# A change to a kernel

A Trainium2 kernel in Tile. Each change is traced through the code before it is run; then its result is given, and at the end why.

## The reference

~~~python
import jax, jax.numpy as jnp
from jax import lax
import numpy as np
D_MODEL = 1024
BATCH = 1
SEQ = 1024
DEPTH = 1
CHUNK = 64
RET_HEADS = 4
RET_QK_DIM = 256
RET_V_DIM = 256
RET_QK = RET_HEADS * RET_QK_DIM
RET_V = RET_HEADS * RET_V_DIM
POOL_WINDOWS = (2, 4, 8, 16)
POOL_GROUPS = 4
POOL_GROUP_DIM = 256
POOL_WIDTH = POOL_GROUPS * POOL_GROUP_DIM
N_BRANCH = 2
IN_WIDTH = 2 * RET_QK + 2 * RET_V + POOL_WIDTH + N_BRANCH * D_MODEL
D_FF = 2816
ROPE_BASE = 10000.0
NORM_EPS = 1e-6
FFN_RES_WEIGHT = 0.5
kernel_name = "hybrid_retention_pool_macaron"
def rmsnorm(x, g):
    xf = x.astype(jnp.float32)
    y = xf * lax.rsqrt(jnp.mean(xf * xf, axis=-1, keepdims=True) + NORM_EPS)
    return (y * g.astype(jnp.float32)).astype(x.dtype)
def swiglu_ffn(x, w_in, w_out):
    gate, up = jnp.split(x @ w_in, 2, axis=-1)
    return (jax.nn.silu(gate) * up) @ w_out
def rotary(x):
    s, d = x.shape[1], x.shape[-1]
    half = d // 2
    inv_freq = ROPE_BASE ** (-jnp.arange(half, dtype=jnp.float32) / half)
    ang = jnp.arange(s, dtype=jnp.float32)[:, None] * inv_freq[None, :]
    cos = jnp.cos(ang)[None, :, None, :].astype(x.dtype)
    sin = jnp.sin(ang)[None, :, None, :].astype(x.dtype)
    x1, x2 = x[..., :half], x[..., half:]
    return jnp.concatenate([x1 * cos - x2 * sin, x1 * sin + x2 * cos], axis=-1)
def retention(q, k, v):
    b, s, h, dk = q.shape
    dv = v.shape[-1]
    nc = s // CHUNK
    log_gamma = jnp.log(1.0 - 2.0 ** (-5.0 - jnp.arange(h, dtype=jnp.float32)))
    idx = jnp.arange(CHUNK, dtype=jnp.float32)
    inner_decay = jnp.exp(log_gamma[:, None, None] * jnp.abs(idx[:, None] - idx[None, :]))
    q_decay = jnp.exp(log_gamma[None, :] * (idx[:, None] + 1.0))
    k_decay = jnp.exp(log_gamma[None, :] * (CHUNK - 1.0 - idx[:, None]))
    chunk_decay = jnp.exp(log_gamma * CHUNK)
    qc = q.reshape(b, nc, CHUNK, h, dk)
    kc = k.reshape(b, nc, CHUNK, h, dk)
    vc = v.reshape(b, nc, CHUNK, h, dv)
    scores = jnp.einsum("bnchd,bnshd->bnhcs", qc, kc) * inner_decay[None, None]
    inner = jnp.einsum("bnhcs,bnshe->bnche", scores, vc)
    def step(state, inp):
        q_i, k_i, v_i = inp
        cross = jnp.einsum("bchd,bhde->bche", q_i * q_decay[None, :, :, None], state)
        new_state = state * chunk_decay[None, :, None, None] + jnp.einsum(
            "bchd,bche->bhde", k_i * k_decay[None, :, :, None], v_i)
        return new_state, cross
    state0 = jnp.zeros((b, h, dk, dv), jnp.float32)
    xs = (qc.transpose(1, 0, 2, 3, 4), kc.transpose(1, 0, 2, 3, 4), vc.transpose(1, 0, 2, 3, 4))
    _, cross = lax.scan(step, state0, xs)
    out = inner + cross.transpose(1, 0, 2, 3, 4)
    return out.reshape(b, s, h, dv)
def multiscale_pool(p, w_group, scale):
    b, s, _ = p.shape
    pf = p.astype(jnp.float32).reshape(b, s, POOL_GROUPS, POOL_GROUP_DIM)
    cs = jnp.concatenate([jnp.zeros((b, 1, POOL_GROUPS, POOL_GROUP_DIM), jnp.float32),
                          jnp.cumsum(pf, axis=1)], axis=1)
    t = jnp.arange(s, dtype=jnp.float32)
    outs = []
    for g, w in enumerate(POOL_WINDOWS):
        cs_g = cs[:, :, g]
        shifted = jnp.pad(cs_g[:, : s + 1 - w], ((0, 0), (w - 1, 0), (0, 0)))
        count = jnp.minimum(t + 1.0, float(w))[None, :, None]
        outs.append((cs_g[:, 1:] - shifted) / count - pf[:, :, g])
    pooled = jnp.stack(outs, axis=2)
    mixed = jnp.einsum("bsgc,gcd->bsgd", pooled, w_group.astype(jnp.float32))
    return (mixed.reshape(b, s, POOL_WIDTH) * scale.astype(jnp.float32)).astype(p.dtype)
def setup_inputs(seed: int = 0) -> dict:
    key = jax.random.key(seed)
    ks = jax.random.split(key, 20)
    f32 = jnp.float32
    def nrm(k, shape, fan_in):
        return jax.random.normal(k, shape, f32) * (fan_in ** -0.5)
    def gain(k, shape):
        return 1.0 + 0.02 * jax.random.normal(k, shape, f32)
    return {
        "x": jax.random.normal(ks[0], (BATCH, SEQ, D_MODEL), f32),
        "norm_ffn1": gain(ks[1], (DEPTH, D_MODEL)),
        "ffn1_w_in": nrm(ks[2], (DEPTH, D_MODEL, 2 * D_FF), D_MODEL),
        "ffn1_w_out": nrm(ks[3], (DEPTH, D_FF, D_MODEL), D_FF),
        "norm_mix": gain(ks[4], (DEPTH, D_MODEL)),
        "w_in": nrm(ks[5], (DEPTH, D_MODEL, IN_WIDTH), D_MODEL),
        "gate_bias": 0.02 * jax.random.normal(ks[6], (DEPTH, N_BRANCH, D_MODEL), f32),
        "pool_w": nrm(ks[7], (DEPTH, POOL_GROUPS, POOL_GROUP_DIM, POOL_GROUP_DIM), POOL_GROUP_DIM),
        "pool_scale": gain(ks[8], (DEPTH, POOL_WIDTH)),
        "w_ret_up": nrm(ks[9], (DEPTH, RET_V, D_MODEL), RET_V),
        "w_pool_up": nrm(ks[10], (DEPTH, POOL_WIDTH, D_MODEL), POOL_WIDTH),
        "w_out": nrm(ks[11], (DEPTH, D_MODEL, D_MODEL), D_MODEL),
        "norm_ffn2": gain(ks[12], (DEPTH, D_MODEL)),
        "ffn2_w_in": nrm(ks[13], (DEPTH, D_MODEL, 2 * D_FF), D_MODEL),
        "ffn2_w_out": nrm(ks[14], (DEPTH, D_FF, D_MODEL), D_FF),
        "norm_final": gain(ks[15], (D_MODEL,)),
    }
def reference(x, norm_ffn1, ffn1_w_in, ffn1_w_out, norm_mix, w_in, gate_bias, pool_w,
              pool_scale, w_ret_up, w_pool_up, w_out, norm_ffn2, ffn2_w_in, ffn2_w_out,
              norm_final):
    b, s, _ = x.shape
    split_points = [RET_QK, 2 * RET_QK, 2 * RET_QK + RET_V, 2 * RET_QK + 2 * RET_V,
                    2 * RET_QK + 2 * RET_V + POOL_WIDTH]
    h = x
    for l in range(DEPTH):
        h = h + FFN_RES_WEIGHT * swiglu_ffn(rmsnorm(h, norm_ffn1[l]), ffn1_w_in[l], ffn1_w_out[l])
        u = rmsnorm(h, norm_mix[l])
        proj = u @ w_in[l]
        q, k, v, g_ret, p, gates = jnp.split(proj, split_points, axis=-1)
        q = rotary(q.reshape(b, s, RET_HEADS, RET_QK_DIM))
        k = rotary(k.reshape(b, s, RET_HEADS, RET_QK_DIM)) * (RET_QK_DIM ** -0.5)
        v = v.reshape(b, s, RET_HEADS, RET_V_DIM)
        ret = retention(q.astype(jnp.float32), k.astype(jnp.float32), v.astype(jnp.float32))
        ret = ret * lax.rsqrt(jnp.mean(ret * ret, axis=-1, keepdims=True) + NORM_EPS)
        ret = ret.reshape(b, s, RET_V).astype(proj.dtype) * jax.nn.silu(g_ret)
        pool_out = multiscale_pool(p, pool_w[l], pool_scale[l])
        gate = jax.nn.sigmoid(gates.reshape(b, s, N_BRANCH, D_MODEL) + gate_bias[l])
        merged = gate[:, :, 0] * (ret @ w_ret_up[l]) + gate[:, :, 1] * (pool_out @ w_pool_up[l])
        h = h + merged @ w_out[l]
        h = h + FFN_RES_WEIGHT * swiglu_ffn(rmsnorm(h, norm_ffn2[l]), ffn2_w_in[l], ffn2_w_out[l])
    return rmsnorm(h, norm_final)
_drawn_inputs = setup_inputs
def setup_inputs(seed=0):
    import zlib
    import numpy as np
    out = dict(_drawn_inputs(seed))
    spreads = {}
    factors = {'norm_ffn1': 5.562,
     'norm_mix': 3.919,
     'gate_bias': 8.0,
     'pool_scale': 20.9,
     'norm_ffn2': 21.38,
     'norm_final': 8.187}
    for name, (base, spread) in spreads.items():
        noise = np.random.default_rng([zlib.crc32(name.encode()), seed]).standard_normal(out[name].shape)
        drawn = base * np.exp(spread * noise) if base else spread * noise
        out[name] = __import__('jax').numpy.asarray(drawn.astype(out[name].dtype))
    for name, factor in factors.items():
        out[name] = (out[name] * factor).astype(out[name].dtype)
    return out
~~~

## The kernel

This version passes the check below. Parts that the changes do not touch are left out, as marked.

~~~python
from collections import deque
from contextlib import ExitStack, nullcontext
from itertools import chain
import numpy as np
import concourse.bass as bass
from concourse import mybir
from concourse._compat import with_exitstack
F32 = mybir.dt.float32
F32R = mybir.dt.float32r
BF16 = mybir.dt.bfloat16
AF = mybir.ActivationFunctionType
ALU = mybir.AluOpType
ADD, SUB, MUL = ALU.add, ALU.subtract, ALU.mult
P = 128
S = 1024
D = 1024
KT = D // P
H = S // 2
# ... lines 19 to 25 left out
V_FFN1, V_MIX, V_FFN2, V_FINAL, V_SCALE, V_B0, V_B1, V_ONE = (i * KT for i in range(8))
# ... lines 27 to 36 left out
class Flow:
    def __init__(self):
        self.back, self.rate = deque(), 2
    def run(self, steps):
        ahead = deque()
        for step in chain(steps, [None] * LOOK):
# ... lines 43 to 45 left out
            if len(ahead) > LOOK:
                done = ahead.popleft()
# ... lines 48 to 54 left out
    def until(self, ready):
        while not ready():
            self.back.popleft()()
    def add(self, *work):
        self.back.extend(work)
@with_exitstack
def block_kernel(ctx: ExitStack, tc, x, x_tok, vecs, f1_in, f1_out, w_in, w_v, pool_w, w_ret, w_pool, w_o,
# ... lines 62 to 64 left out
    tt = nc.vector.tensor_tensor
    stt = nc.vector.scalar_tensor_tensor
    act = nc.scalar.activation
    copy = nc.scalar.copy
    soon = tc.high_priority
    flow = Flow()
# ... lines 71 to 73 left out
    dr = ctx.enter_context(tc.tile_pool(name="dr", bufs=1, space=bass.MemoryType.DRAM))
# ... lines 75 to 77 left out
        return sb.tile([P, 2, H], F32R, tag="tl", bufs=N_TL, name=name)
    def wt(name):
        return sb.tile([P, 2, 8, P], F32R, tag="wt", bufs=N_WT, name=name)
    def raw(name):
        return sb.tile([P, S], F32, tag="raw", bufs=N_RAW, name=name)
    def tl(name):
        return sb.tile([P, S], F32, tag="tl", bufs=N_TL, name=name)
    def t4(name):
        return sb.tile([P, S], F32, tag="t4", bufs=N_T4, name=name)
# ... lines 87 to 92 left out
    def load(dst, src):
        nc.sync.dma_start(dst, src)
    def spill(name, n, width=S):
        return [dr.tile([P, width], F32, tag=f"{name}{i}", name=f"{name}{i}") for i in range(n)]
    def half(t, j):
        return t[:, j * H : (j + 1) * H]
# ... lines 99 to 104 left out
        act(hi, src, AF.Copy, scale=by)
        stt(lo, src, by, hi.bitcast(F32), MUL, SUB)
    def operand(src, name):
        m = mv(name)
        split(m[:, 0], m[:, 1], src)
        return m
    def weights(src, name):
        w = wt(name)
        n = src.shape[-1] // P
        split(flat(w, 0, n), flat(w, 1, n), src)
        return w
    def mm3(dst, w, m, start, stop):
        mm(dst, w[0], m[0], start=start, stop=False, skip_group_check=True)
        mm(dst, w[0], m[1], start=False, stop=False, skip_group_check=True)
        mm(dst, w[1], m[0], start=False, stop=stop, skip_group_check=True)
# ... lines 120 to 195 left out
    class Next(Norm):
        def __init__(self, name, gain, keep=None, within=2):
# ... lines 198 to 202 left out
        def quarter(self, mt, tokens, src):
            self.tiles[mt, tokens.start // H] = src
            if self.keep is not None:
                load(self.keep[mt][:, tokens], src)
            self.square(mt, tokens, src)
        def put(self, n, i, src, by=None):
            m = mv(f"{self.name}{n}{i}")
            if by is None:
                split(m[:, 0], m[:, 1], src)
            else:
                split_scaled(m[:, 0], m[:, 1], src, by)
            self.M[n, i] = m
        def g(self, mt, v=None):
            v = vec if v is None else v
            return v[:, self.gain + mt : self.gain + mt + 1]
        def r11(self, i):
            self.put("R11", i, self.tiles[i, 0], self.g(i))
        def r12(self, i):
            self.put("R12", i, self.tiles[i, 1], self.g(i))
        def r22(self, i):
            R22 = self.tiles[i + 4, 1]
            act(R22, R22, AF.Copy, scale=self.g(i + 4))
        def t2(self, i):
            R11, R12, R22 = self.tiles[i, 0], self.tiles[i, 1], self.tiles[i + 4, 1]
            t1 = self.t1s[i] = c2(f"{self.name}t1{i}")
            tt(t1, R12, R11, SUB)
            stt(R11, t1, self.g(i, neg), R22, MUL, ADD)
            self.put("T2", i, R11)
        def t1(self, i):
            self.put("T1", i, self.t1s.pop(i), self.g(i))
        def t3(self, i):
            R12, R22 = self.tiles[i, 1], self.tiles[i + 4, 1]
            stt(R12, R12, self.g(i, neg), R22, MUL, ADD)
            self.put("T3", i, R12)
        def r21(self, i):
            self.put("R21", i, self.tiles[i + 4, 0], self.g(i + 4))
        def p22(self, i):
            self.put("R22", i, self.tiles[i + 4, 1])
        def inner(self, n):
            near, far = slice(0, HD), slice(HD, H)
            R = [self.M["R22", i] for i in range(4)]
            at = {"x11": (0, near), "x12": (0, far), "x21": (2, near), "x22": (2, far), "t3": (0, far)}
            form = lambda x: [(R[at[x][0] + z], at[x][1]) for z in range(2)]
            def less(d, a, b):
                tt(d, a[0], b[0], SUB)
                q = c2(f"{self.name}less{len(self.raws)}")[:, :HD]
                tt(q, a[1], b[1], SUB)
                tt(d, d, q, ADD)
            def less_whole(d, a, t):
                tt(d, a[0], t, SUB)
                tt(d, d, a[1], ADD)
# ... lines 254 to 260 left out
            name, make = (("t1", lambda d, z: less(d, part("x12", z), part("x11", z))),
                          ("t2", lambda d, z: less_whole(d, part("x22", z), self.raws["t1"][:, halves[z]])),
                          ("t4", lambda d, z: less_whole(d, part("x21", z), self.raws["t2"][:, halves[z]])),
                          ("t3", lambda d, z: less(d, part("x22", z), part("x12", z))))[n]
# ... lines 265 to 267 left out
            if name == "t3":
                for z, (m, sl) in enumerate(form("t3")):
                    split(*parts(m, sl), t[:, halves[z]])
                self.M["in", "t3"] = form("t3")
# ... lines 272 to 275 left out
        def t4_(self, i):
            R21, T2 = self.tiles[i + 4, 0], self.tiles[i, 0]
            stt(R21, R21, self.g(i + 4), T2, MUL, SUB)
            self.put("T4", i, R21)
        def work(self, *steps):
            for f in steps:
                for i in range(4):
                    flow.add(lambda f=f, i=i: f(i))
        def stats(self, sums=None):
            def go():
                r = inverse_root(sums if sums is not None else token_sums(self.ssq, range(8), self.name), D, self.name)
                self.r_tok = r
                rb = t4(f"{self.name}rb")
                spread_by_dma(r, self.name, rb)
                self.rb = rb
            flow.add(go)
        def operand(self, n, i):
            flow.until(lambda: (n, i) in self.M)
            return self.M[n, i]
        def rms(self):
            flow.until(lambda: self.rb is not None)
# ... lines 297 to 303 stand in the diff
        def fresh(n):
            return raw(f"{tag}{n}")[:, :width]
        def blocks():
            needs = {0: ("L11",), 1: ("L21", "L22"), 2: ("L21", "L22"), 3: ("L21", "L22"), 4: ("L12",), 5: ("L12",), 6: ("L22",)}
            for name in dict.fromkeys(name for n in order for name in needs[n]):
                t[name] = fresh(name)
                load(t[name], src[("L11", "L21", "L22", "L12").index(name)])
        def sums():
            if "S1" in t:
                return
            t["S1"] = fresh("S1")
            tt(t["S1"], t["L21"], t["L22"], ADD)
            t["S3"] = t.pop("L21")
            tt(t["S3"], t["L11"], t["S3"], SUB)
        def s2():
            if "S2" not in t:
                t["S2"] = t.pop("L11")
                tt(t["S2"], t["S1"], t["S2"], SUB)
        def s4():
            s2()
            t["S4"] = t["S2"]
# ... lines 325 to 330 stand in the diff
                    s2()
                t["w", n] = weights(t[n], f"{tag}w{n}")
            return go
        def prod(z, dst, w, m, start, stop):
            for i in range(4):
                mm3(G[z][dst], parts(t["w", w], 4 * z + i), parts(nx.operand(m, i)), start and i == 0, stop and i == 3)
        def u(z, n):
            G[z][n] = c2(f"{outs[z][0]}{n}")
            return G[z][n]
        def b1(z):
            g, name = G[z], outs[z][0]
            g["a"] = bank(f"{name}a")
            prod(z, "a", "L11", "R11", True, False)
            g["b"] = sum_bank(f"{name}b")
            with soon():
                copy(g["b"], g["a"])
        def b6(z):
            prod(z, "b", "S2", "T2", False, False)
            with soon():
                copy(u(z, "v"), G[z]["b"])
        def fourth(z):
            if "b5" in G[z] and "p7" in G[z]:
                with soon():
                    outs[z][1]((1, 1), G[z]["b"], G[z]["p7"])
        def b5(z):
            prod(z, "b", "S1", "T1", False, False)
            G[z]["b5"] = True
            fourth(z)
        def b7(z):
            G[z]["e"] = bank(f"{outs[z][0]}e")
            prod(z, "e", "S3", "T3", True, False)
            with soon():
                copy(u(z, "p7"), G[z]["e"])
            fourth(z)
        def b2(z):
            prod(z, "a", "L12", "R21", False, True)
            with soon():
                outs[z][1]((0, 0), G[z]["a"], None)
        def second(z, extra=None):
            with soon():
                outs[z][1]((0, 1), G[z]["b"], extra)
            ended(z)
        def b3(z):
            prod(z, "b", "S4", "R22", False, True)
            second(z)
        def b4(z):
            prod(z, "e", "L22", "T4", False, True)
            with soon():
                outs[z][1]((1, 0), G[z]["e"], G[z]["v"])
            ended(z)
        def ended(z):
            G[z]["ends"] = G[z].get("ends", 0) + 1
            if G[z]["ends"] == 2:
                outs[z][2]()
        near, far = slice(0, HD), slice(HD, H)
        def prep_inner():
            s4()
            a = t["S4"]
            o = t["L12"] if ("w", "L12") in t else fresh("in")
            a0, a1, b0, b1 = (a[:, n * HD : (n + 1) * HD] for n in range(4))
            d0, d1, e0, e1 = (o[:, n * HD : (n + 1) * HD] for n in range(4))
            tt(d0, b0, b1, ADD)
            tt(d1, d0, a0, SUB)
            tt(e0, a0, b0, SUB)
            tt(e1, a1, d1, SUB)
            wa, wo = weights(a, f"{tag}wS4"), weights(o, f"{tag}win")
            t["in"] = {"p1": (wa, 0), "p2": (wa, 2), "p4": (wa, 6), "p5": (wo, 0), "p6": (wo, 2), "p7": (wo, 4),
                       "p3": (wo, 6)}
        def small(dst, n, x, start):
            w, k = t["in"][n]
            flow.until(lambda: ("in", x) in nx.M)
            for z, (m, at) in enumerate(nx.M["in", x]):
                mm3(dst, parts(w, k + z), parts(m, at), start and z == 0, z == 1)
        def body_inner():
            x, y = bank(f"{tag}x")[:, near], bank(f"{tag}y")[:, near]
            ea, eb = c2(f"{tag}ea"), c2(f"{tag}eb")
            A, B = G[0]["b"], G[1]["b"]
            small(x, "p1", "x11", True)
            with soon():
                copy(ea[:, near], x)
            small(A[:, near], "p2", "x21", False)
            small(y, "p5", "t1", True)
            small(x, "p6", "t2", False)
            with soon():
                copy(ea[:, far], x)
                tt(ea[:, far], y, ea[:, far], ADD)
            small(A[:, far], "p3", "x22", False)
            small(B[:, near], "p4", "t4", False)
            second(0, ea)
            small(x, "p7", "t3", False)
            with soon():
                copy(eb[:, near], x)
                tt(eb[:, far], y, eb[:, near], ADD)
            second(1, eb)
# ... lines 425 to 430 stand in the diff
              steps(prep("S3", sums), b7), steps(prep("L12"), b2), None, steps(prep("L22"), b4)]
        by[5] = [(prep_inner, body_inner)] if inner else steps(prep("S4", s4), b3)
        return by
    def in_turn(nx, made, first=range(7), middle=(0, 3, 1, 4, 2, 5, 6), final=(0, 1, 3, 2, 5, 4, 6), apart=0):
        made = list(made)
        for k, p in enumerate(made):
            order = first if k == 0 else final if p is made[-1] else middle
            by = p(order, 0 < nx.within <= k)
            late = apart if p is made[-1] else 0
            for z, n in enumerate(order[: 7 - late]):
                if (k + 1, z) == (nx.within, 1):
                    flow.add(*(lambda i=i: nx.inner(i) for i in range(3)))
                yield from by[n]
                if (k + 1, n) == (nx.within, 5):
                    yield none, lambda: flow.add(lambda: nx.inner(3))
            for z in range(2):
                for n in order[7 - late :]:
                    yield by[n][z]
    def plain(M, nk, src, name, evac):
        t = {}
        for q in range(0, nk, 4):
            def prep(q=q):
                if q == 0:
                    r = raw(f"{name}raw")
                    load(r[:, : nk * P], src)
                    t["w"] = weights(r[:, : nk * P], f"{name}w")
            def body(q=q):
                if q == 0:
                    t["dst"] = [bank(f"{name}d{j}") for j in range(2)]
                for i in range(4):
                    w = parts(t["w"], q + i)
                    m = [parts(M(q + i)[j]) for j in range(2)]
                    first, final = q + i == 0, q + i == nk - 1
                    for j in range(2):
                        mm(t["dst"][j], w[0], m[j][0], start=first, stop=False)
                        mm(t["dst"][j], w[0], m[j][1], start=False, stop=False)
                    for j in range(2):
                        mm(t["dst"][j], w[1], m[j][0], start=False, stop=final)
                if q + 4 == nk:
                    evac(t["dst"])
            yield prep, body
    def ffn_in(nx, w, ops, name, start=None):
        R, T, B, T4 = ops
        hid = {}
        def group(g):
            gate_up = []
            def evac(which, in0, in1):
                if not gate_up:
                    new = tl if start and g == 0 else t4
                    gate_up.extend((new(f"{name}g{g}"), new(f"{name}u{g}")))
                tile, j = which
                dst = half(gate_up[tile], j)
                if in1 is not None:
                    tt(dst, in0, in1, ADD)
                elif tile == 0 and nx.rb is not None:
                    tt(dst, in0, half(nx.rb, j), MUL)
                    return
                else:
                    copy(dst, in0)
                if tile == 0:
                    flow.add(lambda: tt(dst, dst, half(nx.rms(), j), MUL))
            def end():
                gate, up = gate_up
                def swish():
                    act(gate, gate, AF.Silu)
                flow.add(lambda: tt(up, up, nx.rms(), MUL), swish, lambda: tt(up, gate, up, MUL))
# ... lines 497 to 502 left out
                def w1():
                    e["n"], e["m"] = t4(f"{name}n{k}"), c2(f"{name}m{k}")
                    tt(half(e["n"], 0), R12, R11, SUB)
                    tt(half(e["n"], 1), R22, R12, SUB)
                    load(B[k], e["n"])
                def w2():
                    tt(R12, R22, half(e["n"], 0), SUB)
                    load(R[k], lo)
                    load(T[k], hi)
                def w3():
                    tt(e["m"], R21, R12, SUB)
# ... lines 514 to 517 left out
        done = ops_done.setdefault(name, set())
# ... lines 519 to 527 left out
    def plain_group(nx, blocks, name, evac, end):
        t, w = {}, {}
        def step(o, i, j):
            def prep():
                if j == 0:
                    if i == 0:
                        w[o] = wt(f"{name}w{o}")
                    split(flat(w[o], 0, 4, 4 * i), flat(w[o], 1, 4, 4 * i), blocks[2 * o + i])
# ... lines 536 to 548 left out
    def ffn_out(ops, ready, w, res, name, sink, end, final=None):
        R, T, B, T4 = ops
        t, acc = {}, {}
        S1, S2, S3 = {}, {}, {}
# ... lines 553 to 559 left out
        def block(n, k):
            r = raw(f"{name}L{n}{k}")[:, : wide(k)]
            load(r.rearrange("p (k c) -> p k c", c=H), w[n, k : min(k + 2, FH)].rearrange("k p c -> p k c"))
            return r
# ... lines 564 to 578 left out
        def of(t, k):
            return half(t, k % 2)
        def w2(k):
            L12 = block(3, k)
# ... lines 583 to 594 left out
        def p6(k):
            L11, L21, L22 = (of(b, k) for b in t["x"])
            s1, s2, s3 = (of(s[k - k % 2], k) for s in (S1, S2, S3))
# ... lines 598 to 615 left out
        def step(n, f, k, where, start, after):
            o = {}
            def prep():
                o["w"], X = f(k)
                o["m"] = operand(X, f"{name}{n}m{k}")
# ... lines 621 to 635 left out
        def quarter(mt, j):
            return at(mt, slice(j * H, (j + 1) * H))
# ... lines 638 to 646 left out
        def onto(mt, j, where, i, last=True):
# ... lines 648 to 682 left out
        flow.rate = 1
# ... lines 684 to 686 left out
        flow.rate = 2
# ... lines 688 to 699 left out
        def near(k):
            def prep():
                l = both("L22", k, lambda z: w[2, z])
                r = both("T4", k, lambda z: T4[z])
                L[k], X[k] = (operand(v, f"{name}p4{n}{k}") for v, n in ((l, "w"), (r, "m")))
# ... lines 705 to 740 left out
    first = Next("n1", V_FFN1, within=3)
# ... lines 742 to 745 left out
        for mt in mts:
# ... lines 747 to 764 left out
        flow.add(lambda t=t: x_square(t))
    first.stats(x_sums)
    ops1 = spill("r", FH), spill("t", FH), spill("b", FH), spill("m", FH, H)
    h1, h2 = spill("h1", KT), spill("h2", KT)
    qs, ks, vs, gs, pooled = (spill(n, KT) for n in ("q", "k", "v", "g", "p"))
    gates = spill("gt", 2 * KT)
    pm, ret = spill("pm", KT), spill("ret", KT)
# ... lines 772 to 794 left out
    def project(kind, n):
        name = f"{kind}{n}"
        pair = []
        scaled = kind in "gpt"
        def evac(which, in0, in1):
            if not pair:
                pair.extend((t4(f"{name}A"), t4(f"{name}B")))
            tile, j = which
            dst = half(pair[tile], j)
            if in1 is None:
                if scaled:
                    tt(dst, in0, half(mix.rms(), j), MUL)
                else:
                    copy(dst, in0)
                return
            tt(dst, in0, in1, ADD)
            if scaled:
                tt(dst, dst, half(mix.rms(), j), MUL)
# ... lines 813 to 829 left out
        def keep(dst):
            for i, z in enumerate(pair):
                load(dst[2 * n + i], z)
            stored.add(name)
# ... lines 834 to 838 left out
        def gate(i):
            z, mt = pair[i], 2 * n + i
            act(z, z, AF.Sigmoid, bias=vec[:, V_B0 + mt : V_B0 + mt + 1])
            load(gates[mt], z)
            if i:
                stored.add(name)
# ... lines 845 to 872 left out
    def values(order, inner):
        L11, L21, L22, L12 = range(4)
        raws, w, b, U = {}, {}, {}, {}
        def block(n, h):
            r = raw(f"v_{n}{h}_{len(w)}")
            load(r, w_v[n, h])
            return r
# ... lines 880 to 884 left out
        def p6(h):
            l21, l22 = block(L21, h), block(L22, h)
# ... lines 887 to 892 left out
        def p3(h):
            if h == 0:
                whole(h)
            l12, s2 = block(L12, h), raws.pop(("a", h))
            tt(l12, l12, s2, SUB)
            return l12
        def p7(h):
            l11, l21 = block(L11, h), block(L21, h)
# ... lines 901 to 909 left out
        def of(key, t):
# ... lines 911 to 917 left out
        def keep(o, j, key, t):
            v = of(key, t)
            for z in range(2):
                load(vs[2 * (2 * o + z) + j][:, t * HD : (t + 1) * HD], v[:, z * HD : (z + 1) * HD])
            if t == 3:
                stored.update(f"v{2 * o + z}{j}" for z in range(2))
                if (o, j) == (0, 0):
                    flow.add(units[0].loads, units[0].operands, pools[0][0])
                if (o, j) == (0, 1):
                    flow.add(pools[1][0], pools[2][0])
# ... lines 928 to 938 left out
        def product(name, form, where, start, after):
            def prep(h):
                w[name, h] = weights(name(h), f"vw{len(w)}")
# ... lines 942 to 963 left out
    def projections():
        def pair(n):
# ... lines 966 to 974 left out
        flow.rate = 2
    M = {}
    def pool(n):
        Mg, w = {}, []
        def prep():
            await_stored(f"p{n}")
            for i in range(2):
                r = t4(f"pl{n}{i}")
                load(r, pooled[2 * n + i])
                Mg[i] = [operand(half(r, j), f"pl{n}{i}{j}") for j in range(2)]
            r = c2(f"pw{n}")
            load(r, pool_w[n])
            w.append(weights(r, f"pw{n}"))
# ... lines 988 to 1001 left out
    def pool_up():
        for mt in range(KT):
            def evac(dst, mt=mt):
                gt = raw(f"pg{mt}")
                await_stored(f"t{(KT + mt) // 2}")
                load(gt, gates[KT + mt])
                for j in range(2):
                    tt(half(gt, j), dst[j], half(gt, j), MUL)
                load(pm[mt], gt)
            yield from plain(M.get, KT, w_pool[mt], f"pu{mt}", evac)
    def fillers():
        for n, (prep, body) in enumerate(pools):
# ... lines 1014 to 1020 left out
    class Unit:
# ... lines 1022 to 1068 left out
            self.sa = sb.tile([P, 2, H], F32R, tag="t4", bufs=N_T4, name=f"sma{self.name}")
# ... lines 1070 to 1072 left out
        def turned(self):
# ... lines 1074 to 1076 left out
            for z in range(2):
                m = mv(f"vt{self.name}{z}")
                for t in range(2):
                    n = 2 * z + t
                    sl = slice(t * HD, (t + 1) * HD)
                    split_scaled(m[:, 0, sl], m[:, 1, sl], self.src["v"][:, n * HD : (n + 1) * HD],
                                 col(self.vs, 4 * self.nh + n))
                self.V.append(m)
            for z in range(2 - self.nh):
# ... lines 1086 to 1093 left out
                self.kt.append(m)
        def cell(self, b, t):
            return b[:, t * HD : (t + 1) * HD]
        def span(self, z, state, states):
            ob = bank(f"ob{self.name}{z}")
            for j, t, m, o in ((0, 0, self.sa, 2 * z * P), (0, 1, self.sa, 2 * z * P + P), (1, 1, self.sb, z * P)):
                mm3(self.cell(ob, t), parts(m, slice(o, o + P)), parts(self.V[z], slice(j * HD, (j + 1) * HD)),
                    j == 0 and t == 0, j == t and state is None)
            if state is not None:
                for t in range(2):
                    o = (2 * z + t) * P
                    for i in range(2):
                        mm3(self.cell(ob, t), parts(self.Q[i], slice(o, o + P)),
                            parts(state, slice(i * HD, (i + 1) * HD)), False, i == 1)
            last = self.nh == 1 and z == 1
            if not last:
                begun = state is not None
                for i in range(2):
                    for j in range(2):
                        o = j * HD + i * P
                        mm3(self.cell(states, i), parts(self.kt[z], slice(o, o + P)),
                            parts(self.V[z], slice(j * HD, (j + 1) * HD)), not begun and i == 0 and j == 0, j == 1)
                state = sb.tile([P, 2, H], F32R, tag="t4", bufs=N_T4, name=f"state{self.name}{z}")
                split(state[:, 0], state[:, 1], states)
            if z == 0:
                self.O[self.nh] = t4(f"o{self.name}")
            o = self.O[self.nh]
            copy(half(o, z), ob)
# ... lines 1122 to 1126 left out
        def first(self, before):
# ... lines 1128 to 1137 left out
                    for t in range(4):
                        sl = self.O[nh][:, t * HD : (t + 1) * HD]
                        act(sl, sl, AF.Copy, scale=col(r, 4 * nh + t))
        def finish(self, last=False):
            for i in range(2):
                await_stored(f"g{self.h}")
                g = (tl if last else t4)(f"rg{self.h}{i}")
                load(g, gs[2 * self.h + i])
                for nh in range(2):
                    b = bank(f"ot{self.h}{nh}{i}")
                    for t in range(4):
                        o = t * HD + i * P
                        nc.tensor.transpose(b[:, t * P : (t + 1) * P], self.O[nh][:, o : o + P], ident)
                    tt(half(g, nh), b, half(g, nh), MUL)
                if last:
# ... lines 1153 to 1158 stand in the diff
        for kt in range(6):
            r = t4(f"ret{kt}")
            load(r, ret[kt])
            up.tiles.update({(kt, j): half(r, j) for j in range(2)})
# ... lines 1163 to 1168 stand in the diff
                if f is not None:
                    yield f
        def first(n):
            if n + 1 < len(units):
                after = units[n + 1]
                if after.nh == 1:
                    after.follow(units[n])
                after.operands()
            units[n].first(units[n - 1])
        def turned(n):
            units[n].turned()
            if n + 1 < len(units):
                units[n + 1].loads()
        yield none, units[0].scores
        yield from fill()
        yield none, lambda: turned(0)
        yield from fill()
        for n, u in enumerate(units):
            yield none, lambda n=n: first(n)
            if n == 0:
                yield from fill()
            if n + 1 < len(units):
                yield none, units[n + 1].scores
# ... lines 1192 to 1197 stand in the diff
                yield none, lambda n=n: turned(n + 1)
            yield from fill(2 if n < 2 else 1)
        yield none, take
        yield from fill(2)
# ... lines 1202 to 1260 stand in the diff
        FAR = slice(HD, H)
        def __init__(self, name):
            super().__init__(name)
            self.O, self.before, self.sums, self.late = {}, {}, {}, []
        def quarter(self, mt, tokens, src):
            self.square(mt, tokens, src)
            act(src, src, AF.Copy, scale=fin_gain[:, mt : mt + 1])
        def tile(self, name):
            return sb.tile([P, S], F32, tag="mv", bufs=N_MV, name=f"{self.name}{name}")
        def small(self, name):
            return sb.tile([P, 8], F32, tag="st", bufs=10, name=f"{self.name}{name}")[:, :1]
        def turn(self, first, z, tiles):
            if not self.O:
                self.gain = self.tile("gain")
                load(self.gain, gain_row.to_broadcast([P, D]))
                self.O.update((z, self.tile(f"o{z}")) for z in range(2))
            b = bank(f"{self.name}turn{first}{z}")
            for i, t in enumerate(tiles):
                nc.tensor.transpose(b[:, i * P : (i + 1) * P], t, ident)
            if first:
                self.before[z] = c2(f"{self.name}before{z}")
                copy(self.before[z], b)
# ... lines 1283 to 1287 left out
            nc.vector.tensor_scalar(col(s, 2), col(s, 0), 1.0 / D, EPS, MUL, ADD)
        def rows(self, z, b):
            o, s, h = self.O[z], self.sums[z], c2(f"{self.name}h{z}")
            junk = c2(f"{self.name}junkb{z}")
            with soon():
                stt(h, b, 0.5, self.before[z], MUL, ADD)
# ... lines 1294 to 1301 left out
        def root(self, sums, name, plus=None):
# ... lines 1303 to 1306 left out
            act(r0, sums, AF.Sqrt, bias=eps if plus is None else plus, scale=1.0 / D)
            nc.vector.tensor_scalar(v, sums, 1.0 / D, EPS if plus is None else plus, MUL, ADD)
# ... lines 1309 to 1312 left out
            stt(r, t, -3.0, r1, ADD, MUL)
            return r
        def end(self, part, acc):
            tokens = (slice(H, S), slice(0, HD))[part]
            name, j, at = f"fin{part}", tokens.start // H, {}
            def stats():
                sums = token_sums(self.ssq, range(tokens.start // P, tokens.stop // P), name)
                r = self.root(sums, name)
                if part == 0:
                    at["b"] = c2(f"{name}b")
                    spread_by_dma(r, name, at["b"])
                else:
                    at["b"] = spread(r, name)
# ... lines 1326 to 1329 left out
            self.late.extend(lambda n=n: scale(n) for n in range(KT // 2))
            flow.add(stats)
            if part:
                flow.add(*self.late)
    fin = Last("n4")
    def second():
        for n, step in enumerate(ffn_in(ffn2, f2_in, ops2, "c")):
            flow.rate = 1 if n < 14 else 2
            yield step
    flow.run(chain(ffn1(), projections(), retention(), merge(), second(),
                   ffn_out(ops2, ops_done.setdefault("c", set()), f2_out, h2, "d", fin.quarter, fin.end, fin)))
    flow.some(-1)
def tables():
# ... lines 1343 to 1345 left out
    ang = (np.arange(S, dtype=f)[None, :] * inv[:, None]).astype(f)
# ... lines 1347 to 1366 left out
def lay_out(i):
    def tiles(w):
        k, n = w.shape
        return w.reshape(k // P, P, n // P, P).transpose(2, 1, 0, 3).reshape(n // P, P, k)
    def quads(w, groups):
        t = tiles(w).reshape(-1, P, 2, H)
        at = ((0, 0), (1, 0), (1, 1), (0, 1))
        return np.stack([np.stack([np.concatenate([t[g[o], :, i] for g in groups[n : n + 2]], axis=1) for o, i in at])
                         for n in range(0, len(groups), 2)])
    def columns(w):
        t = w.reshape(2, 2, 2, P, 2, H)
        at = ((0, 0), (1, 0), (1, 1), (0, 1))
        return np.stack([t[i, :, :, :, o].transpose(0, 2, 1, 3).reshape(2, P, S) for o, i in at])
    def halves(w):
        t = w.reshape(2, FH, P, 2, H)
        return np.stack([t[0, :, :, 0], t[0, :, :, 1], t[1, :, :, 1], t[1, :, :, 0]])
    swiglu = lambda pairs: [(g, g + FT) for gs in pairs for g in gs]
    first = {"q": 0, "k": KT, "g": 3 * KT, "p": 4 * KT, "t": 5 * KT}
    mixer = [(first[kind] + 2 * n, first[kind] + 2 * n + 1) for kind, n in ORDER]
    rope, decay, consts = tables()
    cols = [i["norm_ffn1"], i["norm_mix"], i["norm_ffn2"], i["norm_final"], i["pool_scale"], i["gate_bias"],
            np.ones(D, np.float32)]
    vecs = np.concatenate([np.asarray(v).reshape(-1, P) for v in cols]).T
    return {
        "x": np.asarray(i["x"]).reshape(S, D).T.reshape(KT, P, S),
        "x_tok": np.asarray(i["x"]).reshape(8, P, D),
        "vecs": vecs,
        "f1_in": quads(i["ffn1_w_in"][0], swiglu(SWIGLU_FIRST)),
        "f1_out": halves(i["ffn1_w_out"][0]),
        "w_in": quads(i["w_in"][0], mixer),
        "w_v": columns(i["w_in"][0][:, 2 * D : 3 * D]),
# ... lines 1398 to 1404 stand in the diff
        "rope": rope,
        "decay": decay,
        "consts": consts,
    }
def kernel(**inputs):
    import concourse.bacc as bacc
    import concourse.tile as tile
    from concourse.bass_utils import run_bass_kernel_spmd as run
    arrays = {n: np.ascontiguousarray(a) for n, a in lay_out({k: np.asarray(v) for k, v in inputs.items()}).items()}
    nc = bacc.Bacc("TRN2", target_bir_lowering=False, num_devices=1, dynamic_dma_scratch_size=1024)
    args = [nc.dram_tensor(f"in_{n}", a.shape, F32, kind="ExternalInput").ap() for n, a in arrays.items()]
    args.append(nc.dram_tensor("out_0", (KT, P, S), F32, kind="ExternalOutput").ap())
    with tile.TileContext(nc) as tc:
        block_kernel(tc, *args)
    r = run(nc, [{f"in_{n}": a for n, a in arrays.items()}], core_ids=[0])
    o = r.results[0]["out_0"].reshape(D, S)
    out = o.T.copy()
    out[HD:H] = o[:, HD:H].reshape(HD, D)
    return out.reshape(1, S, D)
~~~

## The check

Each version is built for the chip and then run in the instruction-level simulator with its race detector on. The run must end, and the outputs must be finite and agree with the reference within bounds. A version can fail by a data race, a semaphore race, a deadlock, NaN or inf, wrong values, a read of memory that it has not written, or a refusal by the build. The simulator fills memory that was never written with NaN and refuses most reads of bytes that still belong to an earlier tile. Tile gives a tile its slot at its first write; tiles of one tag take their slots in the order in which the code first writes them, while other ready work may be reordered; a deadlock over slots is found when the kernel is built.

## Change 1, to the kernel above

~~~diff
--- before.py
+++ after.py
@@ -297,7 +297,7 @@
             return self.rb
     def none():
         pass
-    def strassen(nx, src, outs, order, inner=False):
+    def strassen(nx, src, outs, order, inner=False, ready=False):
         t, G = {}, [{} for _ in outs]
         width = len(outs) * H
         tag = outs[0][0]
@@ -325,6 +325,10 @@
             tt(t["S4"], t["L12"], t["S4"], SUB)
         def prep(n, make=None):
             def go():
+                if ready:
+                    t["w", n] = wt(f"{tag}w{n}")
+                    load(t["w", n].bitcast(F32), src[n])
+                    return
                 if make:
                     make()
                 if n == "S2":
@@ -425,6 +429,8 @@
         def steps(f, body):
             return [(none if z else f, lambda z=z: body(z)) for z in range(len(outs))]
         def first_prep():
+            if ready:
+                return prep("L11")()
             blocks()
             t["w", "L11"] = weights(t["L11"], f"{tag}wL11")
         by = [steps(first_prep, b1), steps(prep("S2", sums), b6), steps(prep("S1", sums), b5),
@@ -1153,6 +1159,38 @@
                     up.tiles.update({(2 * self.h + i, j): half(g, j) for j in range(2)})
                 else:
                     load(ret[2 * self.h + i], g)
+    o_forms = [{n: dr.tile([P, 2, 8, P], F32, tag=f"of{k}{n}", name=f"of{k}{n}")
+                for n in ("L11", "S2", "S1", "S3", "L12", "S4", "L22")} for k in range(2)]
+    def out_weights(k):
+        t = {}
+        def block(n):
+            r = raw(f"o{k}{n}_{len(t)}")
+            t[len(t)] = r
+            load(r, w_o[k, n])
+            return r
+        def keep(n, r):
+            load(o_forms[k][n], weights(r, f"ow{k}{n}").bitcast(F32))
+        def l11():
+            keep("L11", block(0))
+        def s1():
+            t["S"] = block(1)
+            tt(t["S"], t["S"], block(2), ADD)
+            keep("S1", t["S"])
+        def s2():
+            tt(t["S"], t["S"], block(0), SUB)
+            keep("S2", t["S"])
+        def s4():
+            tt(t["S"], block(3), t["S"], SUB)
+            keep("S4", t["S"])
+        def s3():
+            r = block(0)
+            tt(r, r, block(1), SUB)
+            keep("S3", r)
+        def l12():
+            keep("L12", block(3))
+        def l22():
+            keep("L22", block(2))
+        return l11, l12, s3, s1, s2, s4, l22
     units = [Unit(h, nh) for h in range(NH) for nh in range(2)]
     up = Next("ru", V_ONE, within=0)
     def take():
@@ -1163,6 +1201,7 @@
         up.work(up.r11)
     def retention():
         filler = fillers()
+        coming = chain(out_weights(0), out_weights(1))
         def fill(n=1):
             for _ in range(n):
                 f = next(filler, None)
@@ -1192,6 +1231,8 @@
             yield none, u.second
             if n == 0:
                 yield from fill()
+            if n:
+                flow.add(*(f for f, _ in zip(coming, range(2))))
             if u.nh == 0 and n:
                 yield none, units[n - 1].finish
             if n + 1 < len(units):
@@ -1202,59 +1243,74 @@
         yield none, lambda: units[-1].finish(True)
         yield none, lambda: up.work(up.r22, up.t2, up.t1, up.t3, up.r21, up.p22, up.t4_)
         yield from fill(2 * KT)
-    MG = {}
+    mg = Next("mg", V_ONE, within=0)
     def group(i):
-        pair = []
+        pair, G, done = [], {}, []
         name = f"ru{i}"
+        order = [(1, 1), (0, 0), (0, 1), (1, 0)] if i < 2 else [(0, 0), (1, 1), (1, 0), (0, 1)]
+        def gate(which):
+            z, j = which
+            mt = i + 4 * z
+            g = G[which] = tl(f"rg{mt}{j}")
+            load(half(g, 0), half(gates[mt], j))
+            load(half(g, 1), half(pm[mt], j))
         def evac(which, in0, in1):
             if not pair:
                 pair.extend((t4(f"{name}A"), t4(f"{name}B")))
-            tile, j = which
-            dst = half(pair[tile], j)
+                gate(which)
+            n = order.index(which)
+            if n < 3:
+                gate(order[n + 1])
+            z, j = which
+            dst, g = half(pair[z], j), G[which]
+            mg.tiles[i + 4 * z, j] = dst
             if in1 is None:
-                copy(dst, in0)
+                tt(dst, in0, half(g, 0), MUL)
             else:
                 tt(dst, in0, in1, ADD)
-        def gate(z):
-            mt, t = i + 4 * z, pair[z]
-            g, o = tl(f"rgt{mt}"), raw(f"rpm{mt}")
-            load(g, gates[mt])
-            load(o, pm[mt])
-            for j in range(2):
-                flow.add(lambda j=j: tt(half(t, j), half(t, j), half(g, j), MUL),
-                         lambda j=j: tt(half(t, j), half(t, j), half(o, j), ADD))
-            def put():
-                MG[mt] = [operand(half(t, j), f"mg{mt}{j}") for j in range(2)]
-            flow.add(put)
+                flow.add(lambda: tt(dst, dst, half(g, 0), MUL))
+            flow.add(lambda: tt(dst, dst, half(g, 1), ADD))
+            done.append(which)
+            forms = {(0, 0): [mg.r11], (1, 1): [mg.p22], (1, 0): [mg.r21]}.get(which, [])
+            if which != (1, 0) and len({(0, 0), (0, 1), (1, 1)}.intersection(done)) == 3:
+                forms += [mg.t2, mg.t3, mg.t1]
+            if len(done) == 4:
+                forms += [mg.t4_]
+            flow.add(*(lambda f=f: f(i) for f in forms))
+        return name, evac, none
+    def output(i):
+        pair = []
+        name = f"wo{i}"
+        def begun():
+            if not pair:
+                pair.extend(t4(f"{name}{z}") for z in range(2))
+                for z in range(2):
+                    load(pair[z], h1[i + 4 * z])
+        def evac(which, in0, in1):
+            begun()
+            z, j = which
+            mt, dst = i + 4 * z, half(pair[z], j)
+            tt(dst, in0, dst, ADD)
+            if in1 is not None:
+                flow.add(lambda: tt(dst, dst, in1, ADD))
+            flow.add(lambda: ffn2.quarter(mt, slice(j * H, (j + 1) * H), dst))
+            if (z, j) == (0, 0):
+                flow.add(lambda: ffn2.r11(i))
+            if (z, j) == (1, 1):
+                flow.add(lambda: ffn2.r22(i))
+            if (z, j) == (0, 1):
+                flow.add(lambda: ffn2.t2(i), lambda: ffn2.t1(i))
         def end():
-            for z in range(2):
-                gate(z)
+            if i == 3:
+                ffn2.work(ffn2.t3)
+                ffn2.stats()
+                ffn2.work(ffn2.r21, ffn2.p22, ffn2.t4_)
         return name, evac, end
-    PAIRED = (0, 4, 1, 5, 2, 6, 3, 7)
-    def merged(n):
-        mt = PAIRED[n]
-        flow.until(lambda: mt in MG)
-        return MG[mt]
     def merge():
         yield from in_turn(up, (lambda *how, n=n: strassen(up, [w_ret[n, k] for k in range(4)], [group(2 * n), group(2 * n + 1)], *how)
                                 for n in range(2)), middle=(0, 3, 1, 4, 2, 6, 5), final=(0, 3, 1, 4, 2, 6, 5), apart=2)
-        for mt in PAIRED:
-            def evac(dst, mt=mt):
-                base, h = tl(f"h1_{mt}"), t4(f"h2_{mt}")
-                load(base, h1[mt])
-                for j in range(2):
-                    tt(half(h, j), dst[j], half(base, j), ADD)
-                for j in range(2):
-                    flow.add(lambda j=j: ffn2.quarter(mt, slice(j * H, (j + 1) * H), half(h, j)))
-                i = mt - 4
-                if i >= 0:
-                    flow.add(lambda: ffn2.r11(i), lambda: ffn2.r22(i), lambda: ffn2.t2(i),
-                             lambda: ffn2.t1(i))
-                if mt == 7:
-                    ffn2.work(ffn2.t3)
-                    ffn2.stats()
-                    ffn2.work(ffn2.r21, ffn2.p22, ffn2.t4_)
-            yield from plain(merged, KT, w_o[mt], f"wo{mt}", evac)
+        yield from in_turn(mg, (lambda *how, n=n: strassen(mg, o_forms[n], [output(2 * n), output(2 * n + 1)], *how, ready=True)
+                                for n in range(2)), first=(0, 4, 3, 1, 2, 6, 5), final=(0, 4, 3, 1, 2, 5, 6), apart=0)
     ffn2 = Next("n3", V_FFN2, h2)
     ops2 = spill("r2", FH), spill("t2", FH), spill("b2", FH), spill("m2", FH, H)
     class Last(Norm):
@@ -1398,7 +1454,7 @@
         "pool_w": i["pool_w"][0].reshape(4, 2, P, 2 * P).transpose(0, 2, 1, 3).reshape(4, P, 4 * P),
         "w_ret": quads(i["w_ret_up"][0], [(n, n + 4) for n in range(4)]),
         "w_pool": tiles(i["w_pool_up"][0]),
-        "w_o": tiles(i["w_out"][0]).reshape(KT, P, 2, 4, P).transpose(0, 1, 3, 2, 4).reshape(KT, P, D),
+        "w_o": quads(i["w_out"][0], [(n, n + 4) for n in range(4)]),
         "f2_in": quads(i["ffn2_w_in"][0], swiglu(SWIGLU)),
         "f2_out": halves(i["ffn2_w_out"][0]),
         "gain_row": np.asarray(i["norm_final"]).reshape(1, D),
~~~

### Trace

1. The hunks in order.
   - `strassen` gains `ready`. With it, `prep` allocates a `wt` tile and DMAs `src[n]` into it, and `first_prep` skips `blocks()`.
   - `o_forms` adds 2 × 7 DRAM tiles of `[P, 2, 8, P]`. `out_weights(k)` gives seven functions that fill them through `raw` and `wt` tiles.
   - `retention` gains `coming` and, for each unit with `n` nonzero, queues some of those functions on `flow`.
   - `group` now gates per quarter with `tl` tiles, writes `mg.tiles` in `t4` tiles and queues `mg`'s forms.
   - `output` and the second `in_turn` in `merge` replace the `plain` products with `w_o`.
   - `lay_out` gives `w_o` the `quads` layout.

2. Layout of `w_o`. `tiles(w)` is (8, 128, 1024), reshaped to (8, 128, 2, 512). Each stacked entry concatenates two [128, 512] pieces, giving (2, 4, 128, 1024). `load(r, w_o[k, n])` therefore matches a `raw` tile of [128, 1024]. The block order `at` is (0,0), (1,0), (1,1), (0,1), that is L11, L21, L22, L12, the same tuple that `blocks()` indexes.

3. Algebra of `out_weights`. S1 = block 1 + block 2 = L21 + L22; S2 = S1 − block 0; S4 = block 3 − S2; S3 = block 0 − block 1. These agree with `sums`, `s2` and `s4`. The key `t[len(t)]` runs 0, 1, 2, 3, then 5 after "S" enters, so nothing collides. `t["S"]` is changed in place by three functions, so the result is right only if `s1`, `s2` and `s4` all run, in that order.

4. Does the evacuation order match `order` in `group`? For n=0 the order is 0..6: b1, b6, b5, b7 gives (1,1), b2 gives (0,0), b3 gives (0,1), b4 gives (1,0). That is the list for `i < 2`. For n=1, (0,3,1,4,2,6,5): b7 sets p7, b2 gives (0,0), b5 gives (1,1) through `fourth`, b4 gives (1,0), b3 gives (0,1). That is the other list. `G[which]` exists at every evacuation.

5. Are `mg`'s in-place forms ordered? For i < 2: p22, r11, then t2, t3, t1, then r21 and t4_. `r11` reads R11 before `t2` overwrites it, and `t1s` is made by `t2` before `t1` pops it. For i ≥ 2: r11, p22, r21, then t2, t3, t1, t4_. `flow` is a FIFO, so these hold. Leaving out `r22` is harmless because the gain column is `V_ONE`.

6. `output`: n=0 with (0,4,3,1,2,6,5) evacuates (0,0), (1,1), (1,0), (0,1); n=1 with (0,4,3,1,2,5,6) evacuates (0,0), (1,1), (0,1), (1,0). `ffn2.r22` is queued at (1,1), before `t2` at (0,1), in both. The deferred `tt(dst, dst, in1, ADD)` precedes its `quarter` in the queue. For i=3 `end` comes after both last products, so `stats` follows all quarters.

7. Are the seven forms of both `o_forms[k]` written before `merge` reads them? The only caller of `out_weights` queues them by `flow.add(*(f for f, _ in zip(coming, range(2))))`, with `coming = chain(out_weights(0), out_weights(1))`, 14 functions numbered 0 to 13. `units` has `NH` × 2 members. The reference has four heads, so 8 units, and n runs 1..7: two per unit would be exactly 14.

8. The `zip` by hand. `zip` pulls from its first argument before its second. At n=1 it pulls function 0 with 0, function 1 with 1, then pulls function 2, and only then finds `range(2)` exhausted. Function 2 has left `coming` and is not yielded. So each trip queues two functions and loses a third:
   - n=1: queues 0, 1; loses 2, which is `s3` of k=0.
   - n=2: queues 3, 4; loses 5, which is `s4` of k=0.
   - n=3: queues 6, 7; loses 8, which is `l12` of k=1.
   - n=4: queues 9, 10; loses 11, which is `s2` of k=1.
   - n=5: queues 12, 13; then `coming` is empty.
   - n=6 and n=7 queue nothing.

9. Does anything else fill the lost forms? `o_forms` is written only in `keep`, and `keep` is called only in the seven functions; `coming` is named only in `retention`. The lines shown contain no other writer. Thus `of0S3`, `of0S4`, `of1L12` and `of1S2` get no write.

10. Who reads them? `merge` runs `strassen(mg, o_forms[0], …, ready=True)`. Its order (0,4,3,…) does `prep("L11")`, `prep("L12")`, then `prep("S3")`, where `load(t["w", n].bitcast(F32), src[n])` reads `of0S3`, a DRAM tile with no first write and so no content. Later `prep("S4")` reads `of0S4`, and k=1 reads `of1L12` and `of1S2`. The reads happen on every schedule, since the fault lies in plain Python while the kernel is traced.

11. A secondary effect: k=1's `s4` runs without `s2`, so it stores L12 − S1 as S4. It would be a finite error, but it is met after the unwritten reads.

12. Other risks. `mg` needs 28 `mv` tiles after `up`'s 28, and deferred readers hold `c2` and `tl` slots longer. `N_MV`, `N_C2`, `N_TL` and `N_T4` are left out, so no deadlock can be shown. The weights go out as split values and come back by DMA under `bitcast(F32)`, byte for byte; whether the builder objects to a DMA as producer of an F32R operand the Trainium skill does not say.

13. Weighing: the certain fault is the item that `zip` drops each trip, leaving four DRAM weight forms unwritten but read. The forecast is a read of never-written memory, first at `of0S3`. If that read were let through, its bytes would be NaN in the b7 product, and a builder that rejects the unplaced tile outright is the other possibility.

Verdict before the run: it reads memory that it has not written, or goes out of bounds (chance of passing: 3 in 100).

### Result

The version produced NaN or inf.

~~~text
NonfiniteError: of0S3_251 has 262144 nan elements, 100%
~~~

## Trying a fix

Step 8 found this fault and step 10 its reader. `of0S3_251` is the DRAM tile `of0S3`; its 262144 NaN elements are the whole `[P, 2, 8, P]`, 128·2·8·128, hence 100%. The repair must stop `zip` drawing from `coming` beyond the two functions it yields.

~~~diff
--- before.py
+++ after.py
@@ -1233,5 +1233,5 @@
                 yield from fill()
             if n:
-                flow.add(*(f for f, _ in zip(coming, range(2))))
+                flow.add(*(f for _, f in zip(range(2), coming)))
             if u.nh == 0 and n:
                 yield none, units[n - 1].finish
~~~

With `range(2)` first, `zip` stops before it touches `coming`, so seven trips queue all 14 functions, `s2` before `s4` included. The queue runs them before the later `up` forms, so the writes precede the reads in `merge`. The risk is in what the NaN hid: four more functions take `raw` and `wt` slots, `t["S"]` of k=0 lives from one trip to the next, and `mg` and `output` stand untested in value and slots. Chance of passing: 82 in 100.

The patched version passed the check.

The run confirms that with `range(2)` first the kernel passes in the simulator; the patched version was not run on a chip. It cures the fault: the lost functions are now queued, and the patch gives up no part of the change. The forecast's "stand untested in value and slots" goes too far as to slots: the failed version had already been built with `mg` and `output` in it, and a deadlock over slots is found at the build, so of the slots only those with the four added functions were untested. The forecast's "seven trips queue all 14 functions" rests on eight units, and `NH` is left out. The hunks of change 1 passed together; no run tested one alone.

## Why change 1 failed

The deciding rule is Python's order of evaluation, as the code uses it: `zip` pulls from its first argument first, so a shared iterator placed before the bounding range gives up one item that nobody receives. That unwritten memory holds NaN comes from the check's statement.

Before the change no form of `w_o` was doled out in this way: `merge` read `w_o` straight from an input of the kernel, which is filled before the run.

The fault would reach a chip too (not run): the code would multiply by whatever those DRAM bytes held.

The trace in hindsight. The forecast had the right cause; the checker reported NaN in the tile itself. Step 8 decided it, with steps 9 and 10.

Step 3 is false in "The key `t[len(t)]` runs 0, 1, 2, 3, then 5": with all seven run, the keys are 0 to 4, then 6 to 9, because `block(1)` in `s1` takes key 4 before "S" enters. No collision follows.

Steps 8 and 13 overstate with "each trip queues two functions and loses a third" and "drops each trip": four of the seven trips lose one, as step 8's own list shows.

Step 7 inferred eight units from the reference, since `NH` is left out; n=1 alone suffices for the fault. The result settles step 13: the builder accepted the unwritten tile. It also settles step 12's doubt about the F32R operand, since the version reached the simulator. The patched version runs `s2`, so step 11's wrong S4 is gone; its pass also ended step 12's doubt about slots with all the functions queued, as far as this check goes.

To carry over. When a change doles out work from a shared iterator with `zip`, check which argument is pulled first: an iterator placed before the bounding range loses one item per call until it runs dry. Then match every tile that is read to a producer that really got queued.
